# A change to a kernel

A Trainium2 kernel in Tile. Each change is traced through the code before it is run; then its result is given, and at the end why.

## The inputs

From the reference program:

~~~python
D_MODEL = 1024
BATCH = 1
SEQ = 256
DEPTH = 2
CTX_LEN = 256
GRID_W = 64
HEAD_DIM = 64
ROPE_BASE = 10000.0
Q_BLOCK = 128
EPS = 1e-6
N_MOD = 9
N_BRANCH = 4
BRANCH_W = D_MODEL // 2
A_Q_HEADS = BRANCH_W // HEAD_DIM
A_KV_HEADS = 2
A_GROUP = A_Q_HEADS // A_KV_HEADS
B_CH = BRANCH_W
CONV_W = 31
C_HEADS = BRANCH_W // (2 * HEAD_DIM)
C_V_DIM = 2 * HEAD_DIM
D_GROUPS = 4
D_GROUP_CH = BRANCH_W // D_GROUPS
D_FF = 256 * ((8 * D_MODEL // 3 + 255) // 256)
ATTN_SCALE = HEAD_DIM ** -0.5
IN_SIZES = (A_Q_HEADS * HEAD_DIM, A_KV_HEADS * HEAD_DIM, A_KV_HEADS * HEAD_DIM,
            2 * B_CH,
            C_HEADS * 2 * HEAD_DIM, C_HEADS * 2 * HEAD_DIM, C_HEADS * C_V_DIM,
            D_GROUPS * D_GROUP_CH,
            N_BRANCH * D_MODEL)
IN_COLS = sum(IN_SIZES)
kernel_name = 'hybrid_prefix_dit_block'
_drawn_inputs = setup_inputs
def setup_inputs(seed: int = 0) -> dict:
    key = jax.random.key(seed)
    ks = jax.random.split(key, 21)
    def nrm(k, shape, scale):
        return jax.random.normal(k, shape, jnp.float32) * scale
    return {
        'x': nrm(ks[0], (BATCH, SEQ, D_MODEL), 1.0),
        'c': nrm(ks[1], (BATCH, D_MODEL), 1.0),
        'ctx': nrm(ks[2], (BATCH, CTX_LEN, D_MODEL), 1.0),
        'c_ctx': nrm(ks[3], (D_MODEL,), 1.0),
        'ada_w': nrm(ks[4], (DEPTH, D_MODEL, N_MOD * D_MODEL), 0.5 * D_MODEL ** -0.5),
        'ada_b': nrm(ks[5], (DEPTH, N_MOD * D_MODEL), 0.01),
        'norm_g': 1.0 + nrm(ks[6], (DEPTH, 3, D_MODEL), 0.02),
        'ffn_w1': nrm(ks[7], (DEPTH, 2, D_MODEL, D_FF), D_MODEL ** -0.5),
        'ffn_w3': nrm(ks[8], (DEPTH, 2, D_MODEL, D_FF), D_MODEL ** -0.5),
        'ffn_w2': nrm(ks[9], (DEPTH, 2, D_FF, D_MODEL), D_FF ** -0.5),
        'w_in': nrm(ks[10], (DEPTH, D_MODEL, IN_COLS), D_MODEL ** -0.5),
        'qk_norm_a': 1.0 + nrm(ks[11], (DEPTH, 2, HEAD_DIM), 0.02),
        'conv_w': nrm(ks[12], (DEPTH, CONV_W, B_CH), CONV_W ** -0.5),
        'conv_b': nrm(ks[13], (DEPTH, B_CH), 0.01),
        'conv_ln_g': 1.0 + nrm(ks[14], (DEPTH, B_CH), 0.02),
        'conv_ln_b': nrm(ks[15], (DEPTH, B_CH), 0.01),
        'diff_lam': nrm(ks[16], (DEPTH, 4, HEAD_DIM), 0.1),
        'diff_subln_g': 1.0 + nrm(ks[17], (DEPTH, C_V_DIM), 0.02),
        'w_branch': nrm(ks[18], (DEPTH, N_BRANCH, BRANCH_W, D_MODEL), BRANCH_W ** -0.5),
        'w_out': nrm(ks[19], (DEPTH, D_MODEL, D_MODEL), D_MODEL ** -0.5),
        'final_g': 1.0 + nrm(ks[20], (D_MODEL,), 0.02),
    }
def setup_inputs(seed=0):
    import zlib
    import numpy as np
    out = dict(_drawn_inputs(seed))
    spreads = {}
    factors = {'ada_b': 3.831,
     'norm_g': 6.366,
     'qk_norm_a': 8.0,
     'conv_b': 30.493,
     'conv_ln_g': 31.728,
     'conv_ln_b': 60.013,
     'diff_lam': 3.535,
     'diff_subln_g': 27.154,
     'final_g': 8.793}
    for name, (base, spread) in spreads.items():
        noise = np.random.default_rng([zlib.crc32(name.encode()), seed]).standard_normal(out[name].shape)
        drawn = base * np.exp(spread * noise) if base else spread * noise
        out[name] = jnp.asarray(drawn.astype(out[name].dtype))
    for name, factor in factors.items():
        out[name] = (out[name] * factor).astype(out[name].dtype)
    return out
~~~

## The kernel

This version passes the check below. Parts that the changes do not touch are left out, as marked.

~~~python
import math
from contextlib import ExitStack, nullcontext
import numpy as np
import concourse.bacc as bacc
import concourse.bass as bass
import concourse.tile as tile
from concourse import mybir
from concourse.bass_utils import run_bass_kernel_spmd
F32 = mybir.dt.float32
F32R = mybir.dt.float32r
AF = mybir.ActivationFunctionType
ALU = mybir.AluOpType
AX = mybir.AxisListType
E = mybir.EngineType
PSUM = bass.MemoryType.PSUM
L, D, FF = 2, 1024, 2816
DB, FB = D // 128, FF // 128
T = 256
EPS = 1e-6
A_Q, A_K, A_V, B_A, B_G, C_Q, C_K, C_V, D_U, GATE = (
    0, 512, 640, 768, 1280, 1792, 2304, 2816, 3328, 3840)
TAPS = 31
PAD = 15
LAT, CTX, ALL = slice(0, T), slice(T, 2 * T), slice(0, 2 * T)
# ... lines 25 to 31 stand in the diff
    for _n, _w in (("ada_b", 72), ("norm_g", 24), ("conv_w", 4 * TAPS), ("conv_b", 4), ("ln_g", 4),
                   ("ln_b", 4), ("qk_g", 2), ("sub_g", 1)):
        SMALL[_n, _l] = (_at, _w)
        _at += _w
SMALL["final_g"] = (_at, 8)
SMALL["cond"] = (_at + 8, 16)
# ... lines 38 to 45 stand in the diff
EARLY = CONSTS["cos"][0]
def constants():
    out = np.zeros((128, N_CONST), np.float32)
    def put(name, a):
        o, w = CONSTS[name]
        out[:, o:o + w] = a
    put("ones", np.ones((128, 128)))
    put("ident", np.eye(128))
    t = np.arange(T)
    inv = 10000.0 ** (-np.arange(0, 32, 2) / 32)
    row, col = (t // 64)[:, None] * inv, (t % 64)[:, None] * inv
    ang = np.tile(np.concatenate([row, row, col, col], axis=1).T, (2, 1))
    sign = np.where((np.arange(128) % 32) < 16, -1.0, 1.0)[:, None]
    put("cos", np.cos(ang))
    put("sin", np.sin(ang) * sign)
# ... lines 61 to 74 stand in the diff
def spread(main, *sides):
    total, at = sum(c for c, _ in main), 0.0
    done = [0] * len(sides)
    for c, step in main:
        step()
        at += c
        for i, side in enumerate(sides):
            upto = min(len(side), int(len(side) * at / total + 1e-6))
            for f in side[done[i]:upto]:
                f()
            done[i] = upto
def stepped(steps, costs):
    return [(c, lambda: next(steps)) for c in costs]
def both(t):
    return t[:, 0], t[:, 1]
class Chunk:
    def __init__(self, hi, lo):
        self.hi, self.lo = hi, lo
    def __getitem__(self, k):
        return self.hi[:, k], self.lo[:, k]
    def wide(self, k):
        return tuple(t[:, k:k + 4].rearrange("p a b -> p (a b)") for t in (self.hi, self.lo))
class Build:
# ... lines 98 to 100 left out
        self.after = self.region = None
# ... lines 102 to 105 left out
        self.wp = pool("wp", bufs=3)
        self.tmp = pool("tmp", bufs=2)
        self.ps = pool("ps", bufs=1, space=PSUM)
# ... lines 109 to 126 left out
    def cst(self, name):
        o, w = CONSTS[name]
        return self.const[:, o:o + w] if o < EARLY else self.late[:, o - EARLY:o - EARLY + w]
    def temp(self, name, n=512):
        return self.tmp.tile([128, n], F32, tag="t", name=name, bufs=4)
    def held(self, name, n=512):
        return self.tmp.tile([128, n], F32, tag="held", name=name, bufs=2)
    def acc(self, name):
        return self.ps.tile([128, 512], F32, tag="acc", name=name, bufs=2)
    def pair(self, name):
        return self.ps.tile([128, 512], F32, tag="pair", name=name, bufs=2)
    def aux(self, name):
        return self.ps.tile([128, 512], F32, tag="aux", name=name, bufs=4)
    def raw(self, desc, pool=None, tag="raw", bufs=3, soon=True):
# ... lines 141 to 146 left out
    def cut(self, r, low="vector", pool=None, bufs=3, into=None):
        i = len(self.order)
        with self.tc.high_priority():
            if into is None:
                hi, lo = ((pool or self.wp).tile([128, 8, 128], F32R, tag=n, name=f"{n}{i}", bufs=bufs) for n in ("hi", "lo"))
            else:
                hi, lo = (t.rearrange("p (a b) -> p a b", a=8) for t in into)
            hv, lv = (t.rearrange("p a b -> p (a b)") for t in (hi, lo))
            self.nc.scalar.activation(out=hv, in_=r, func=AF.Copy)
            getattr(self.nc, low).tensor_tensor(out=lv, in0=r, in1=hv.bitcast(F32), op=ALU.subtract)
        return Chunk(hi, lo)
    def chunk(self, desc):
        return self.cut(self.raw(desc))
    def columns(self, name, idx, cols):
        return [(name, idx, np.arange(128 * k, 128 * k + 128), cols) for k in range(8)]
    def column(self, name, idx, cols):
        return self.chunk(self.columns(name, idx, cols))
    def mm3(self, out, w, x, start, stop):
        mm = self.nc.tensor.matmul
        mm(out, w[0], x[0], start=start, stop=False)
        mm(out, w[0], x[1], start=False, stop=False)
        mm(out, w[1], x[0], start=False, stop=stop)
    def mm_pair(self, out, w, k, start, stop):
        mm = self.nc.tensor.matmul
        mm(out, w[0], self.nh[:, k], start=start, stop=False)
        mm(out[:, CTX], w[1], self.nh[:, k, LAT], start=False, stop=stop)
    def mm_ahead(self, out, w, k):
        mm = self.nc.tensor.matmul
        x = self.ahead_h[:, k, 0:T + 2]
        mm(out[:, 0:T + 2], w[0], x, start=k == 0, stop=False)
        mm(out[:, LAT], w[0], self.nl[:, k, CTX], start=False, stop=False)
        mm(out[:, 0:T + 2], w[1], x, start=False, stop=k == DB - 1)
    def split(self, hi, lo, src, scale=1.0):
        nc = self.nc
        nc.scalar.activation(out=hi, in_=src, func=AF.Copy, scale=scale)
        if scale == 1.0:
            nc.vector.tensor_tensor(out=lo, in0=src, in1=hi.bitcast(F32), op=ALU.subtract)
        else:
            nc.vector.scalar_tensor_tensor(out=lo, in0=src, scalar=scale, in1=hi.bitcast(F32), op0=ALU.mult,
                                           op1=ALU.subtract)
    def n(self, k, cols):
        return self.nh[:, k, cols], self.nl[:, k, cols]
    def start(self, pool):
        nc, d = self.nc, self.d
        first = [(f"p{n}_{i}", f"ffn_w{n}", i) for i in (0, 1) for n in (1, 3)]
        raw, columns, ready, banks = [], [], [], {}
        def load_group(gi):
            i = len(self.order)
            rows = [(np.arange(128 * k, 128 * k + 128),
# ... lines 196 to 202 left out
        def load_column():
            _, name, i = first[len(columns)]
# ... lines 205 to 234 left out
                nc.tensor.matmul(spin[:, 0:128], self.cst("ones") if w is None else w,
                                 self.cst("ident") if x is None else x, start=True, stop=True)
# ... lines 237 to 256 left out
            ready.append(Chunk(*(pool.tile([128, 8, 128], F32R, tag=n, name=f"{n}f{i}", bufs=4) for n in ("hi", "lo"))))
# ... lines 258 to 315 left out
    def ada(self, l, m, pool):
        nc = self.nc
        raw, st, ahead = [], {}, 4
# ... lines 319 to 322 left out
        def step(k):
            if k == 0:
                st["ps"] = self.aux(f"ada{l}{m}")
            for g in range(4):
                nc.tensor.matmul(st["ps"][32 * g:32 * g + 32, 0:256], self.st[:, k, :], raw[k][:, 256 * g:256 * g + 256],
                                 start=k == 0, stop=k == DB - 1)
            if k + ahead < DB:
                load(k + ahead)
# ... lines 331 to 337 left out
    def ada_rows(self, l, ms, cond, products):
        nc = self.nc
        nc.sync.dma_start(out=cond, in_=self.cond)
        def step(m, b):
            r = self.raw([("ada_w.T", (l,), m * D + 128 * b + np.arange(128), np.arange(D))])
            for s in range(2):
                nc.vector.scalar_tensor_tensor(out=products[:, s], in0=r, scalar=1.0, in1=cond[:, s], op0=ALU.mult,
                                               op1=ALU.mult, accum_out=self.mod[l][:, m * DB + b, s:s + 1])
            if b == DB - 1:
                self.modulated(l, m, self.mod[l][:, m * DB:(m + 1) * DB, :])
        return [lambda m=m, b=b: step(m, b) for m in ms for b in range(DB)]
    def modulated(self, l, m, x, blocks=slice(0, DB)):
# ... lines 350 to 352 left out
        wide = lambda a: a[:, blocks].unsqueeze(2).broadcast_to([128, n, 2])
# ... lines 354 to 373 left out
        ps = self.aux(f"{name}_ps")
# ... lines 375 to 377 left out
            nc.tensor.transpose(ps[:, 128 * i:128 * i + 128], x[:, 128 * i:128 * i + 128], self.cst("ident"))
# ... lines 379 to 385 left out
        def turn(ps=ps):
            for i in range(nt):
                nc.tensor.transpose(ps[:, 128 * i:128 * i + 128], w[:, 128 * i:128 * i + 128], self.cst("ident"))
            return ps[:, 0:n]
        return turn
    def norm_parts(self, l, which, s, r, pooled=()):
# ... lines 392 to 398 left out
        def start(b):
            t[b] = self.temp(f"nt{b}", T)
            scale, shift = mods(b)
# ... lines 402 to 420 left out
    def norm(self, l, which, s, r):
        pooled = (3, 6)
        start, high, low = self.norm_parts(l, which, s, r, pooled)
        def step(i):
            if i - 2 in pooled:
                low(i - 2)
            if i < DB:
                start(i)
            if 0 <= i - 1 < DB:
                high(i - 1)
            if i >= 2 and i - 2 not in pooled:
                low(i - 2)
# ... lines 433 to 457 left out
    def close(self, l, m, last, block, n, x, w, h0s, closing, ready=(), early=0):
# ... lines 459 to 475 left out
        split = lambda low="vector": self.first.append(self.cut(raws.pop(0), low))
# ... lines 477 to 488 left out
        steps = self.norm(l2, which, 0, r)
# ... lines 490 to 501 left out
        self.after, self.level = self.context(l2, which, split, len(raws)), not early
    def close_alone(self, l, m, last, block, n, x, h0s, closing, ready):
# ... lines 504 to 511 left out
        split = lambda: self.first.append(self.cut(raws.pop(0)))
        split()
        for b in last:
# ... lines 515 to 517 left out
            add = self.epilogue(l, m, b, p, LAT, h0s.get(b))
# ... lines 519 to 556 left out
    def ahead(self, l, which, b, between=lambda: None):
        i = 3 * which * DB + b
        scale, h, hi = self.mod[l][:, i + DB, 0:1], self.h[:, b, LAT], self.ahead_h[:, b, 0:T]
# ... lines 560 to 566 left out
        hi, lo = (self.ahead_h[:, :, T + c] for c in (0, 1))
        self.nc.scalar.activation(out=hi, in_=v, func=AF.Copy)
        self.nc.vector.tensor_tensor(out=lo, in0=v, in1=hi.bitcast(F32), op=ALU.subtract)
    def context(self, l, which, split, more):
# ... lines 571 to 575 left out
        def norm():
# ... lines 577 to 654 left out
    def ffn_last(self, l, j):
        nc = self.nc
        with self.tc.tile_pool(name=f"ffn{l}{j}", bufs=1) as pool:
# ... lines 658 to 705 left out
                    nc.tensor.transpose(p[:, 128 * b:128 * b + 128], block(b), self.cst("ident"))
# ... lines 707 to 723 left out
            acc = {(t, f): self.aux(f"y{t}{f}") for t in range(2) for f in range(2)}
            chunks = {}
            def chunk(k):
                raw = self.raw([("ffn_w2", (l, j), np.arange(128 * k, 128 * k + 128), np.arange(128 * b, 128 * b + 128))
                                for b in range(DB)])
                kept = both(pool.tile([128, 2, D], F32R, name=f"w2_{k}")) if FB - late <= k < FB - 3 else None
                chunks[k] = self.cut(raw, into=kept)
            def down(k, t, f):
                wh, wl = chunks[k].wide(4 * f)
                xh, xl = (g[:, k, 128 * t:128 * t + 128] for g in (gh, gl))
                p = acc[t, f]
# ... lines 735 to 739 left out
            def residual(t, c, i):
                f = c.start // 512
                y, p = ht[t][:, c], acc[t, f][:, c.start - 512 * f:c.stop - 512 * f]
                v = self.temp(f"v{t}{i}", c.stop - c.start)
                nc.vector.tensor_tensor(out=v, in0=p, in1=gate[:, c], op=ALU.mult)
                nc.vector.tensor_tensor(out=y, in0=v, in1=y, op=ALU.add)
                nc.scalar.activation(out=v, in_=y, func=AF.Square, accum_out=sums[:, 4 * t + i:4 * t + i + 1])
            def factor(t, n):
                r = root[:, t:t + 1]
                nc.vector.tensor_reduce(out=r, in_=sums[:, 4 * t:4 * t + n], axis=AX.X, op=ALU.add)
                nc.scalar.activation(out=r, in_=r, func=AF.Sqrt, scale=1.0 / D, bias=self.eps)
# ... lines 751 to 754 left out
            cut = lambda f, n=512: slice(512 * f, 512 * f + n)
            for k in range(FB - late):
                chunk(k)
# ... lines 758 to 760 left out
            for k in range(FB - late, FB):
                chunk(k)
# ... lines 763 to 778 left out
            quarters = (slice(512, 768), slice(768, 1024))
            for i, c in enumerate(quarters):
                residual(1, c, 1 + i)
            r = factor(1, 3)
            nc.scalar.activation(out=early_gain, in_=early_gain, func=AF.Copy, scale=r)
# ... lines 784 to 787 left out
    def lambdas(self):
        nc = self.nc
        raw, prod = self.temp("lamraw", 512), self.temp("lamprod", 256)
# ... lines 791 to 794 left out
        for l, lam in enumerate(self.lam):
            init = lambda_init(l)
            nc.vector.tensor_reduce(out=lam[:, 0:2], in_=pv[:, 2 * l:2 * l + 2], axis=AX.X, op=ALU.add)
            nc.scalar.activation(out=lam[:, 0:2], in_=lam[:, 0:2], func=AF.Exp)
            nc.vector.tensor_tensor(out=lam[:, 2:3], in0=lam[:, 1:2], in1=lam[:, 0:1], op=ALU.subtract)
            nc.vector.tensor_scalar(out=lam[:, 2:3], in0=lam[:, 2:3], scalar1=-init, scalar2=None, op0=ALU.add)
            nc.vector.tensor_scalar(out=lam[:, 3:4], in0=self.sm("sub_g", l), scalar1=1.0 - init, scalar2=None,
                                    op0=ALU.mult)
    def mixing_first(self, l):
        return [self.columns("w_in", (l,), np.arange(c, c + 128)) for c in (A_K, A_V, B_G)]
    def mixing(self, l, closing):
        nc = self.nc
        S = 2 if l == 0 else 1
        streams = (0, 1)[:S]
        w = T * S
        cols = slice(0, w)
        with self.tc.tile_pool(name=f"mix{l}", bufs=2) as mp:
            tl = lambda tag, name, bufs, shape=(128, 512), dt=F32: mp.tile(list(shape), dt, tag=tag, name=name,
                                                                            bufs=bufs)
            bank = [self.acc]
            early = {"ak": self.pair("ak"), "av": self.pair("av"), "bg0": self.acc("bg0")}
            self.late = mp.tile([128, N_CONST - EARLY], F32, name="late", bufs=1)
            self.halves(list(early.values()), (512, 512, w))
            nc.sync.dma_start(out=self.late, in_=self.d["late"])
            z = [self.h[:, m, cols] for m in range(DB)] if S == 2 else [[self.h[:, 2 * t + f] for f in (0, 1)] for t in (0, 1)]
            self.park(cols)
            y = {}
            def y_tiles(br, i):
                if (br, i) not in y:
                    y[br, i] = (tl("yh", f"yh{br}{i}", 8, (128, w), F32R), tl("yl", f"yl{br}{i}", 8, (128, w), F32R))
                return y[br, i]
            def win(base, n, name, columns=None):
                if name in early:
                    return early[name]
                wk = self.column("w_in", (l,), np.arange(base, base + 128) if columns is None else columns)
                p = bank[0](name)
# ... lines 831 to 836 stand in the diff
            conv_out = [tl(f"cv{i}", f"cv{i}", 1, (128, S, T)) for i in range(4)]
            pads, half = {}, {}
            def b_gate(i):
                p = win(B_G + 128 * i, w, f"bg{i}")
                half[i] = self.temp(f"bth{i}")
                nc.scalar.activation(out=half[i][:, 0:w], in_=p[:, 0:w], func=AF.Tanh, scale=0.5)
            def b_value(i):
                p = win(B_A + 128 * i, w, f"ba{i}")
                yp = tl("yp", f"yp{i}", 2, (128, S, T + 2 * PAD))
                nc.gpsimd.memset(yp[:, :, 0:PAD], 0.0)
                nc.gpsimd.memset(yp[:, :, PAD + T:], 0.0)
                nc.vector.scalar_tensor_tensor(out=yp[:, :, PAD:PAD + T],
                                               in0=half[i][:, 0:w].rearrange("p (s t) -> p s t", t=T), scalar=1.0,
                                               in1=p[:, 0:w].rearrange("p (s t) -> p s t", t=T),
                                               op0=ALU.add, op1=ALU.mult)
                pads[i] = yp
            def taps(i, k0, k1):
                o, yp = conv_out[i], pads[i]
                for k in range(k0, k1):
                    x, wk = yp[:, :, k:k + T], cw[:, i, k:k + 1]
                    if k == 0:
                        nc.vector.tensor_scalar(out=o, in0=x, scalar1=wk, scalar2=self.sm("conv_b", l)[:, i:i + 1],
                                                op0=ALU.mult, op1=ALU.add)
                    else:
                        nc.vector.scalar_tensor_tensor(out=o, in0=x, scalar=wk, in1=o, op0=ALU.mult, op1=ALU.add)
            cn = {}
            def conv_sum():
                s = cn["sum"] = tl("yp", "cs", 2, (128, S, T + 2 * PAD))[:, :, 0:T]
                nc.vector.tensor_tensor(out=s, in0=conv_out[0], in1=conv_out[1], op=ALU.add)
                for i in (2, 3):
                    nc.vector.tensor_tensor(out=s, in0=s, in1=conv_out[i], op=ALU.add)
            def conv_mean():
                o = [t.rearrange("p s t -> p (s t)") for t in conv_out]
                ps = self.aux("cmean")
                nc.tensor.matmul(ps[:, 0:w].rearrange("p (s t) -> p s t", t=T), self.cst("ones"), cn["sum"], start=True,
                                 stop=True)
                s2 = self.held("cs2")
                for i in range(4):
                    nc.vector.scalar_tensor_tensor(out=o[i], in0=ps[:, 0:w], scalar=-1.0 / 512, in1=o[i],
                                                   op0=ALU.mult, op1=ALU.add)
                    if i == 0:
                        nc.scalar.activation(out=s2[:, 0:w], in_=o[i], func=AF.Square)
                    else:
                        q = self.temp(f"csq{i}")
                        nc.scalar.activation(out=q[:, 0:w], in_=o[i], func=AF.Square)
                        nc.vector.tensor_tensor(out=s2[:, 0:w], in0=s2[:, 0:w], in1=q[:, 0:w], op=ALU.add)
                cn["s2"] = s2
            def conv_rstd():
                cn["r"] = self.rstd(cn["s2"][:, 0:w], w, 512, f"cln{l}")
            def conv_turn():
                cn["r"] = cn["r"]()
            def conv_norm(i):
                o = conv_out[i].rearrange("p s t -> p (s t)")
                nc.vector.tensor_tensor(out=o, in0=o, in1=cn["r"], op=ALU.mult)
                nc.gpsimd.tensor_scalar(out=o, in0=o, scalar1=self.sm("ln_g", l)[:, i:i + 1],
                                        scalar2=self.sm("ln_b", l)[:, i:i + 1], op0=ALU.mult, op1=ALU.add)
                t = self.temp(f"cth{i}")
                nc.scalar.activation(out=t[:, 0:w], in_=o, func=AF.Tanh, scale=0.5)
# ... lines 895 to 935 stand in the diff
                nc.vector.tensor_tensor(out=t[:, LAT], in0=t[:, LAT], in1=self.cst("cos"), op=ALU.mult)
                nc.vector.tensor_tensor(out=rot, in0=rot, in1=self.cst("sin"), op=ALU.mult)
                nc.vector.tensor_tensor(out=t[:, LAT], in0=t[:, LAT], in1=rot, op=ALU.add)
            HALF = ((slice(0, 64), slice(64, 128)), (slice(64, 128), slice(0, 64)))
            def stack_q(t, n, name):
                out = []
                for a, (own, other) in enumerate(HALF):
                    sq = tl("sq", f"{name}{a}", 4, (128, w), F32R)
                    nc.scalar.activation(out=sq[own, 0:n], in_=t[own, 0:n], func=AF.Copy)
                    nc.vector.tensor_tensor(out=sq[other, 0:n], in0=t[own, 0:n], in1=sq[own, 0:n].bitcast(F32),
                                            op=ALU.subtract)
                    out.append(sq)
                return out
            def stack_k(t, name):
                out = []
                for a, (own, other) in enumerate(HALF):
                    kh, kl = both(tl("kk", f"{name}{a}", 3, (128, 2, 512), F32R))
                    for dst in (own, other):
                        nc.scalar.activation(out=kh[dst], in_=t[own], func=AF.Copy)
                    nc.vector.tensor_tensor(out=kl[own], in0=t[own], in1=kh[own].bitcast(F32), op=ALU.subtract)
                    if S == 2:
                        nc.vector.tensor_copy(out=kl[other], in_=kl[own].bitcast(F32))
                    else:
                        nc.scalar.activation(out=kl[other], in_=kl[own].bitcast(F32), func=AF.Copy)
                    out.append((kh, kl))
                return out
            def qk_normed(p, n, g, name):
                t, s = self.held(f"{name}t"), self.temp(f"{name}s")
                nc.scalar.activation(out=t[:, 0:n], in_=p[:, 0:n], func=AF.Copy)
# ... lines 965 to 972 left out
            def scores(sq, kt, qt, name):
                keys = ALL if qt < 2 else CTX
                nk = keys.stop - keys.start
                qs = slice(128 * qt, 128 * qt + 128)
                p = self.aux(f"s{name}")
                nc.tensor.matmul(p[:, 0:nk], sq[:, qs], kt[0][:, keys], start=True, stop=False)
                nc.tensor.matmul(p[:, 0:nk], sq[:, qs], kt[1][:, keys], start=False, stop=True)
                st = tl("stat", f"st{name}", 4, (128, 16))[:, 0:2]
                nc.vector.tensor_reduce(out=st[:, 0:1], in_=p[:, 0:nk], axis=AX.X, op=ALU.max, negate=True)
                e = tl("e", f"e{name}", 4)
# ... lines 983 to 986 left out
            def scaled(e, nk, by):
                nc.scalar.activation(out=e[:, 0:nk], in_=e[:, 0:nk], func=AF.Copy, scale=by)
            def turned(e, nk, name):
                p = self.aux(f"tp{name}")
                for k in range(nk // 128):
                    nc.tensor.transpose(p[:, 128 * k:128 * k + 128], e[:, 128 * k:128 * k + 128], self.cst("ident"))
                t = tl("pt", f"pt{name}", 4)
                nc.scalar.activation(out=t[:, 0:nk], in_=p[:, 0:nk], func=AF.Copy)
                return t
            va = tl("va", "va", 1, (128, 4, 128))
            qg = tl("qg", "qg", 1, (128, 64))[:, 0:1]
            nc.vector.tensor_scalar(out=qg, in0=self.sm("qk_g", l)[:, 0:1], scalar1=0.125, scalar2=None, op0=ALU.mult)
            ak, aq, ae, at = [], {}, {}, {}
            def a_k():
                turn = qk_normed(win(A_K, 512, "ak"), 512, self.sm("qk_g", l)[:, 1:2], f"ak{l}")
                return lambda: ak.extend(stack_k(turn(), "ak"))
            def a_v():
                p = win(A_V, 512, "av")
                t = self.temp("avt")
                nc.scalar.activation(out=t, in_=p, func=AF.Copy)
                tp = self.aux("avp")
                for k in range(4):
                    nc.tensor.transpose(tp[:, 128 * k:128 * k + 128], t[:, 128 * k:128 * k + 128], self.cst("ident"))
                nc.scalar.activation(out=va.rearrange("p a b -> p (a b)"), in_=tp, func=AF.Copy)
            def a_q(j):
                aq[j] = qk_normed(win(None, w, f"aq{j}", a_cols(j)), w, qg, f"aq{l}{j}")
            def a_q_turn(j):
# ... lines 1014 to 1021 left out
            def a_values(j, qt):
                yh, yl = y_tiles(0, j)
                o = self.aux(f"ao{j}{qt}")
# ... lines 1025 to 1029 left out
                qs = slice(128 * qt, 128 * qt + 128)
                self.split(yh[:, qs], yl[:, qs], o[:, 0:128])
            vc = tl("vc", "vc", 1, (128, 4, 512))
            lam = self.lam[l]
            cvp, cq, ck, ce, ct, co, cr = [], {}, {}, {}, {}, {}, {}
            def c_v(k2):
                if k2 == 0:
                    cvp.extend([self.acc("cv0"), self.acc("cv1"), self.pair("cv2"), self.pair("cv3")])
                ch = self.chunk([("w_in", (l,), np.arange(128 * k, 128 * k + 128),
                                  np.arange(C_V + 128 * m, C_V + 128 * m + 128)) for k in (k2, k2 + 1) for m in range(4)])
                for k in (k2, k2 + 1):
                    wh, wl = ch.wide(4 * (k - k2))
                    for t in range(4):
                        nh, nl = self.n(k, slice(128 * t, 128 * t + 128))
# ... lines 1044 to 1046 left out
                if k2 == DB - 2:
                    for t in range(4):
                        nc.scalar.activation(out=vc[:, t], in_=cvp[t], func=AF.Copy)
            def c_q(h):
                p = win(C_Q + 128 * h, w, f"cq{h}")
                t = self.held(f"cqt{h}")
                nc.scalar.activation(out=t[:, 0:w], in_=p[:, 0:w], func=AF.Copy, scale=0.125)
                rope(t)
                cq[h] = stack_q(t, w, f"cq{h}")
            def c_k(h):
                p = win(C_K + 128 * h, 512, f"ck{h}")
                t = self.held(f"ckt{h}")
                nc.scalar.activation(out=t, in_=p, func=AF.Copy)
                rope(t)
                ck[h] = stack_k(t, f"ck{h}")
            def c_scores(h, qt):
# ... lines 1063 to 1066 left out
                nc.vector.scalar_tensor_tensor(out=e0[:, 0:nk], in0=e0[:, 0:nk], scalar=s0[:, 1:2], in1=e1[:, 0:nk],
                                               op0=ALU.mult, op1=ALU.add)
                ce[h, qt] = e0, nk
            def c_turn(h, qt):
                ct[h, qt] = turned(*ce[h, qt], f"c{h}{qt}")
            def c_values(h, qt):
                s = qt // 2
                if qt == 0:
                    co[h] = self.held(f"oc{h}")
                oc = co[h]
                n, k0 = (4, 0) if s == 0 else (2, 2)
                o = self.aux(f"co{h}{qt}")
# ... lines 1079 to 1081 left out
                nc.scalar.activation(out=oc[:, 128 * qt:128 * qt + 128], in_=o[:, 0:128], func=AF.Copy)
            def c_norm(h, qt):
                if qt == 2 * S - 1:
                    oc, q = co[h], self.temp(f"oq{h}")
                    nc.scalar.activation(out=q[:, 0:w], in_=oc[:, 0:w], func=AF.Square)
                    cr[h] = self.rstd(q[:, 0:w], w, 128, f"cs{l}{h}")
            def c_out(h, qt):
                if qt == 2 * S - 1:
                    oc = co[h][:, 0:w]
                    nc.vector.scalar_tensor_tensor(out=oc, in0=oc, scalar=lam[:, 3:4], in1=cr[h](), op0=ALU.mult,
                                                   op1=ALU.mult)
                    self.split(*y_tiles(2, h), oc)
            gates = {}
            def gate(br, m):
                p = win(GATE + br * D + 128 * m, w, f"g{br}{m}")
# ... lines 1097 to 1103 stand in the diff
                    p = self.pair(f"b{br}{m}")
                    for k in range(4):
                        self.mm3(p[:, 0:w], ch[(m - m2) * 4 + k], y[br, k], k == 0, k == 3)
                    t = z[m] if first else self.temp(f"bt{br}{m}", w)
                    nc.vector.scalar_tensor_tensor(out=t, in0=gates[br, m], scalar=1.0, in1=p[:, 0:w], op0=ALU.add,
                                                   op1=ALU.mult)
                    if not first:
                        (nc.vector if br == 1 and m == DB - 1 else nc.gpsimd).tensor_tensor(out=z[m], in0=t, in1=z[m],
                                                                                           op=ALU.add)
            def finish(ms):
                for m in ms:
                    self.split(self.nh[:, m, cols], self.nl[:, m, cols], z[m], 0.5)
            def merge(br, first=False, last=False):
                out = [(8, lambda m=m: gate(br, m)) for m in range(3)]
                for m2 in range(0, DB, 2):
                    out.append((8, lambda m2=m2: branch(br, m2, first)))
                    out += [(8, lambda m=m: gate(br, m)) for m in (m2 + 3, m2 + 4) if m < DB]
# ... lines 1121 to 1132 stand in the diff
                c = GATE + br * D + 512 * f
                ch = self.chunk([("w_in", (l,), np.arange(128 * k, 128 * k + 128), np.arange(c + 128 * m, c + 128 * m + 128))
                                 for k in (k2, k2 + 1) for m in range(4)])
                for t, p in enumerate(gates[br, f]):
                    for k in (k2, k2 + 1):
                        mm3_rows(p, self.n(k, rows_of(t)), ch.wide(4 * (k - k2)), k == 0, k == DB - 1)
                if k2 == DB - 2:
                    for t, p in enumerate(gates[br, f]):
# ... lines 1141 to 1147 stand in the diff
                for t in (0, 1):
                    p = self.pair(f"b{br}{f}{t}")
                    for k in range(4):
                        mm3_rows(p, [v[:, rows_of(t)] for v in y[br, k]], ch[k // 2].wide(4 * (k % 2)), k == 0, k == 3)
                    o = z[t][f] if first else self.temp(f"bt{br}{f}{t}")
                    nc.vector.scalar_tensor_tensor(out=o, in0=gates[br, f][t], scalar=1.0, in1=p, op0=ALU.add, op1=ALU.mult)
                    if not first:
                        (nc.vector if br == 1 and f == 1 else nc.gpsimd).tensor_tensor(out=z[t][f], in0=o, in1=z[t][f],
                                                                                        op=ALU.add)
            def merge_rows(br, first=False):
                out = []
                for f in (0, 1):
                    out += [(8, lambda f=f, k2=k2: gate_rows(br, f, k2)) for k2 in range(0, DB, 2)]
                    out.append((16, lambda f=f: branch_rows(br, f, first)))
                return out
            def turn_rows(m2):
                p = self.aux(f"zt{m2}")
                v = p.rearrange("p (m t) -> p m t", m=2)
                for m in (m2, m2 + 1):
                    for t in (0, 1):
                        nc.tensor.transpose(v[:, m - m2, rows_of(t)], z[t][m // 4][:, 128 * (m % 4):128 * (m % 4) + 128],
                                            self.cst("ident"))
                self.split(self.nh[:, m2:m2 + 2, LAT], self.nl[:, m2:m2 + 2, LAT], v, 0.5)
            h0, columns = {}, {}
            last = tuple(range(DB - 1 - S, DB))
            def block(b, k):
                if b not in columns:
                    columns[b] = self.column("w_out", (l,), np.arange(128 * b, 128 * b + 128))
                return columns[b][k]
            def fetch(b):
                h0[b] = tl("pt", f"h0{b}", 4)
# ... lines 1179 to 1183 left out
            def two_out():
                for b in (0, 1):
                    fetch(b)
                half = [self.project(l, 5, b, block, DB, mixed, w, h0[b], per=6) for b in (0, 1)]
                for _ in (0, 1):
                    for steps in half:
                        next(steps)
            pairs = [(j, qt) for j in range(4) for qt in range(2 * S)]
            n = len(pairs)
            def lagged(stages, extra):
                side = []
                lag = max(d for d, _ in stages)
                for i in range(n + lag):
                    side += extra.get(i, [])
                    for d, f in stages:
                        if 0 <= i - d < n:
                            side.append(lambda f=f, a=pairs[i - d]: f(*a))
                return side
            per = 2 * S
            side_a = lagged([(2, a_values), (1, a_turn), (0, a_scores)],
                            {per * j - d: [lambda f=f, j=j: f(j)] for j in range(1, 4) for d, f in ((2, a_q), (1, a_q_turn))})
            side_c = lagged([(3, c_out), (2, c_values), (2, c_norm), (1, c_turn), (0, c_scores)],
                            {per * h - 1: [lambda h=h: c_q(h), lambda h=h: c_k(h)] for h in range(1, 4)})
            conv = [lambda i=i, k=k: taps(i, k, min(k + 3, TAPS)) for i in range(4) for k in range(0, TAPS, 3)]
            nconv = len(conv) // 4
            conv_tail = [conv_sum, conv_mean, conv_rstd, conv_turn] + [lambda i=i: conv_norm(i) for i in range(4)]
            turn = a_k()
            a_v()
            b_gate(0)
            b_value(0)
            turn()
            for k in range(0, DB, 2):
                c_v(k)
            a_q(0)
# ... lines 1218 to 1245 stand in the diff
            def cut_first(i):
                if i == 0:
                    into = both(tl("vc", "first0", 1, (128, 2, D), F32R))
                else:
                    into = [tl("kk", f"first{i}{c}", 3, (128, 2, 512), F32R).rearrange("p a b -> p (a b)") for c in (0, 1)]
                ready.append(self.cut(self.raw(closing[2][i]), into=into))
            if S == 2:
                main = merge(1, last=True)
                main.append((16, two_out))
                main += [(8, lambda b=b: out_proj(b)) for b in range(2, last[0])]
                main[-2:-2] = [(0, lambda: cut_first(0))]
                main.append((0, lambda: cut_first(1)))
                spread(main)
# ... lines 1259 to 1261 left out
            else:
                self.ahead_h = tl("ahead", "ahead", 1, (128, DB, T + 64), F32R)
                self.ahead_shift(1, 2)
                ada = self.ada(1, 8, mp)
                main = [f for _, f in merge(1)]
                between = {2: ada[0:2], 4: [lambda: cut_first(0)], 6: ada[2:4], 8: [lambda: turn_rows(0), lambda: turn_rows(2)],
                           9: [lambda: cut_first(1)]}
                for i, f in enumerate(main):
                    for g in between.get(i, ()):
# ... lines 1271 to 1276 left out
                half = [self.project(l, 5, b, block, DB, mixed, w, h0[b], per=4) for b in (0, 1)]
# ... lines 1278 to 1303 left out
def small_params(a):
    out = np.zeros((128, N_SMALL), np.float32)
    def put(key, v):
        o, w = SMALL[key]
        out[:, o:o + w] = v
    fm = lambda v: v.reshape(-1, 128).T
    for l in range(L):
        put(("ada_b", l), fm(a["ada_b"][l]))
        put(("norm_g", l), fm(a["norm_g"][l].reshape(-1)))
        put(("conv_w", l), a["conv_w"][l].reshape(TAPS, 4, 128).transpose(2, 1, 0).reshape(128, -1))
        put(("conv_b", l), fm(a["conv_b"][l]))
        put(("ln_g", l), fm(a["conv_ln_g"][l]))
        put(("ln_b", l), fm(a["conv_ln_b"][l]))
        put(("qk_g", l), np.concatenate([a["qk_norm_a"][l], a["qk_norm_a"][l]], axis=1).T)
        put(("sub_g", l), a["diff_subln_g"][l][:, None])
    put("final_g", fm(a["final_g"]))
    put("cond", np.stack([a["c"][0].reshape(8, 128).T, a["c_ctx"].reshape(8, 128).T], axis=2).reshape(128, 16))
    return out
def kernel(**inputs):
# ... lines 1323 to 1325 left out
    arrays = {
        "h0": np.ascontiguousarray(np.concatenate([fm(a["x"][0]), fm(a["ctx"][0])], axis=2)),
# ... lines 1328 to 1342 left out
    for i, desc in enumerate(b.order):
        at = 0
        for name, idx, rows, cols in desc:
            m = a[name[:-2]][idx].T if name.endswith(".T") else a[name][idx]
            if rows[-1] - rows[0] == len(rows) - 1:
                part = m[rows[0]:rows[-1] + 1][:, cols]
# ... lines 1349 to 1356 left out
~~~

## The check

Each version is built for the chip and then run in the instruction-level simulator with its race detector on. The run must end, and the outputs must be finite and agree with the reference within bounds. A version can fail by a data race, a semaphore race, a deadlock, NaN or inf, wrong values, a read of memory that it has not written, or a refusal by the build. The simulator fills memory that was never written with NaN and refuses most reads of bytes that still belong to an earlier tile. Tile gives a tile its slot at its first write; tiles of one tag take their slots in the order in which the code first writes them, while other ready work may be reordered; a deadlock over slots is found when the kernel is built.

## Change 1, to the kernel above

~~~diff
--- before.py
+++ after.py
@@ -25,7 +25,6 @@
 N_CHUNKS = L * ((2 * 3 * DB * FB + DB * 62 + 16 * DB + 64) // 8 + 72)
 def a_cols(j):
     return np.concatenate([np.arange(64 * j, 64 * j + 64), np.arange(256 + 64 * j, 256 + 64 * j + 64)])
-MIRRORED = np.concatenate([np.arange(64), [64], 128 - np.arange(1, 64)])
 SMALL = {}
 _at = 0
 for _l in range(L):
@@ -38,8 +37,8 @@
 N_SMALL = _at + 24
 CONSTS = {}
 _at = 0
-for _n, _w in (("ones", 128), ("ident", 128), ("cos", T), ("sin", T), ("chan", 192),
-               ("ce", 128), ("se", 128), ("co", 128), ("so", 128)):
+for _n, _w in (("ones", 128), ("ident", 128), ("cos", T), ("sin", T), ("cc", 128), ("cs", 128),
+               ("te", 128), ("to", 128)):
     CONSTS[_n] = (_at, _w)
     _at += _w
 N_CONST = _at
@@ -61,14 +60,11 @@
     k = np.arange(128)
     th = 2 * np.pi * np.outer(k, k) / 128
     norm = 1.0 / math.sqrt(T * 128)
-    put("chan", np.concatenate([np.cos(th)[:, 0:64], np.sin(th)[:, 0:64], np.cos(th)[:, 64:65], np.zeros((128, 63))],
-                               axis=1) * norm)
-    te = 2 * np.pi * np.outer(k, 2 * k) / T
-    to = 2 * np.pi * np.outer(k, 2 * k + 1) / T
-    put("ce", np.cos(te))
-    put("se", -np.sin(te))
-    put("co", np.cos(to))
-    put("so", -np.sin(to))
+    put("cc", np.cos(th) * norm)
+    put("cs", np.sin(th) * norm)
+    even, odd = (2 * np.pi * np.outer(k, 2 * np.arange(64) + e) / T for e in (0, 1))
+    put("te", np.concatenate([np.cos(even), np.cos(np.pi * k)[:, None], np.sin(even)[:, 1:]], axis=1))
+    put("to", np.concatenate([np.cos(odd), np.sin(odd)], axis=1))
     return out
 def lambda_init(l):
     return 0.8 - 0.6 * math.exp(-0.3 * l)
@@ -831,6 +827,12 @@
                 for k in range(DB):
                     self.mm3(p[:, 0:n], wk[k], self.n(k, slice(0, n)), k == 0, k == DB - 1)
                 return p
+            def mm3_rows(out, x, w, start, stop):
+                mm = nc.tensor.matmul
+                mm(out, x[0], w[0], start=start, stop=False)
+                mm(out, x[0], w[1], start=False, stop=False)
+                mm(out, x[1], w[0], start=False, stop=stop)
+            rows_of = lambda t: slice(128 * t, 128 * t + 128)
             cw = tl("cw", "cw", 1, (128, 4 * TAPS + 4))[:, 0:4 * TAPS].rearrange("p (i k) -> p i k", k=TAPS)
             nc.vector.tensor_scalar(out=cw, in0=self.sm("conv_w", l).rearrange("p (i k) -> p i k", k=TAPS),
                                     scalar1=0.5, scalar2=None, op0=ALU.mult)
@@ -895,41 +897,41 @@
                 nc.vector.scalar_tensor_tensor(out=o, in0=t[:, 0:w], scalar=1.0, in1=o, op0=ALU.add, op1=ALU.mult)
                 yh, yl = y_tiles(1, i)
                 self.split(yh, yl, o, 0.5)
-            fsd, fab = {}, {}
-            def f_columns(g):
-                p = win(D_U + 128 * g, w, f"du{g}")
-                u = self.temp(f"u{g}")
-                nc.scalar.activation(out=u[:, 0:w], in_=p[:, 0:w], func=AF.Copy)
-                uv = u[:, 0:w].rearrange("p (s e t) -> p s e t", e=2, t=128)
-                sd = tl("e", f"sd{g}", 4, (128, S, 2, 128))
-                nc.vector.tensor_tensor(out=sd[:, :, 0], in0=uv[:, :, 0], in1=uv[:, :, 1], op=ALU.add)
-                nc.vector.tensor_tensor(out=sd[:, :, 1], in0=uv[:, :, 0], in1=uv[:, :, 1], op=ALU.subtract)
-                fsd[g] = sd
+            u, fpq = [], {}
+            def f_columns(k2):
+                if k2 == 0:
+                    u.extend(p(f"du{i}") for i, p in enumerate([self.acc, self.acc, self.pair, self.pair][-2 * S:]))
+                ch = self.chunk([("w_in", (l,), np.arange(128 * k, 128 * k + 128), np.arange(c, c + 128))
+                                 for k in (k2, k2 + 1) for c in range(D_U, D_U + 512, 128)])
+                for i, p in enumerate(u):
+                    for k in (k2, k2 + 1):
+                        mm3_rows(p, self.n(k, rows_of(i)), ch.wide(4 * (k - k2)), k == 0, k == DB - 1)
+                    if k2 == DB - 2 and i % 2:
+                        v = self.temp(f"u{i}")
+                        nc.scalar.activation(out=v, in_=u[i - 1], func=AF.Copy)
+                        for e, op in enumerate((ALU.add, ALU.subtract)):
+                            nc.vector.tensor_tensor(out=self.h[:, 3 + i + e], in0=v, in1=p, op=op)
+            def f_tokens(g):
+                q = self.aux(f"fa{g}")
+                for s in range(S):
+                    for e, name in enumerate(("te", "to")):
+                        nc.tensor.matmul(q[:, 256 * s + e:256 * s + 256:2], self.h[:, 4 + 2 * s + e, 128 * g:128 * g + 128],
+                                         self.cst(name), start=True, stop=True)
+                fpq[g] = tl("pt", f"pq{g}", 4)
+                nc.scalar.activation(out=fpq[g][:, 0:w], in_=q[:, 0:w], func=AF.Copy)
             def f_channels(g):
-                for s in range(S):
-                    q = self.aux(f"fa{g}{s}")
-                    for e in range(2):
-                        nc.tensor.matmul(q[:, 256 * e:256 * e + 129], fsd[g][:, s, e], self.cst("chan")[:, 0:129],
-                                         start=True, stop=True)
-                    a = tl("pt", f"ab{g}{s}", 4, (128, 2, 2, 128))
-                    v = q.rearrange("p (e f) -> p e f", e=2)
-                    copy = lambda out, x, by: nc.scalar.activation(out=out, in_=x, func=AF.Copy, scale=by)
-                    copy(a[:, :, :, 0:64], v[:, :, 0:128].rearrange("p e (c f) -> p e c f", c=2), 1.0)
-                    copy(a[:, :, 0, 65:128], v[:, :, 1:64], 1.0)
-                    copy(a[:, :, 0, 64:65], v[:, :, 128:129], 1.0)
-                    copy(a[:, :, 1, 64:128], v[:, :, 64:128], -1.0)
-                    fab[g, s] = a
-            def f_tokens(g):
-                o = self.aux(f"fo{g}")
-                for s in range(S):
-                    for e, (cn_, sn_) in enumerate((("ce", "se"), ("co", "so"))):
-                        v = o[:, 256 * s + 128 * e:256 * s + 128 * e + 128]
-                        nc.tensor.matmul(v, fab[g, s][:, e, 0], self.cst(cn_), start=True, stop=False)
-                        nc.tensor.matmul(v, fab[g, s][:, e, 1], self.cst(sn_), start=False, stop=True)
+                by = lambda a: a.rearrange("p (s r) -> p s r", r=T)
+                o, pq = self.aux(f"fo{g}"), by(fpq[g][:, 0:w])
+                ov = by(o[:, 0:w])
+                nc.tensor.matmul(ov[:, :, 0:129], self.cst("cc"), pq[:, :, 0:129], start=True, stop=True)
+                nc.tensor.matmul(ov[:, :, 129:T], self.cst("cs"), pq[:, :, 129:T], start=True, stop=True)
+                sine, f = (by(self.temp(f"f{n}{g}")[:, 0:w]) for n in ("s", "t"))
+                nc.scalar.activation(out=sine[:, :, 1:128], in_=ov[:, :, 129:T], func=AF.Copy)
+                nc.scalar.activation(out=f[:, :, 0:129:128], in_=ov[:, :, 0:129:128], func=AF.Copy)
+                nc.vector.tensor_tensor(out=f[:, :, 1:128], in0=ov[:, :, 1:128], in1=sine[:, :, 1:128], op=ALU.subtract)
+                nc.vector.tensor_tensor(out=f[:, :, 255:128:-1], in0=ov[:, :, 1:128], in1=sine[:, :, 1:128], op=ALU.add)
                 yh, yl = y_tiles(3, g)
-                src = o[:, 0:w].rearrange("p (s e r) -> p s r e", s=S, e=2)
-                form = lambda a: a.rearrange("p (s r e) -> p s r e", s=S, e=2)
-                self.split(form(yh), form(yl), src)
+                self.split(by(yh), by(yl), f)
             def rope(t):
                 rot = self.temp("rot", T)
                 nc.vector.stream_shuffle(out=rot, in_=t[:, LAT], mask=[(i + 16) % 32 for i in range(32)])
@@ -1097,7 +1099,7 @@
                 gates[br, m] = tl("gate", f"gt{br}{m}", 3, (128, w))
                 nc.scalar.activation(out=gates[br, m], in_=p[:, 0:w], func=AF.Tanh, scale=0.5)
             def branch(br, m2, first):
-                rows = lambda k: a_cols(k) if br == 0 else 128 * k + (MIRRORED if br == 3 else np.arange(128))
+                rows = lambda k: a_cols(k) if br == 0 else 128 * k + np.arange(128)
                 ch = self.chunk([("w_branch", (l, br), rows(k), np.arange(128 * m, 128 * m + 128))
                                  for m in (m2, m2 + 1) for k in range(4)])
                 for m in (m2, m2 + 1):
@@ -1121,12 +1123,6 @@
                     if last and m2 >= 4:
                         out.append((0, lambda m2=m2: finish(range(6) if m2 == 4 else (m2, m2 + 1))))
                 return out
-            def mm3_rows(out, x, w, start, stop):
-                mm = nc.tensor.matmul
-                mm(out, x[0], w[0], start=start, stop=False)
-                mm(out, x[0], w[1], start=False, stop=False)
-                mm(out, x[1], w[0], start=False, stop=stop)
-            rows_of = lambda t: slice(128 * t, 128 * t + 128)
             def gate_rows(br, f, k2):
                 if k2 == 0:
                     gates[br, f] = [self.acc(f"g{br}{f}{t}") for t in (0, 1)]
@@ -1141,7 +1137,7 @@
                         g = gates[br, f][t] = tl("gate", f"gt{br}{f}{t}", 4)
                         nc.scalar.activation(out=g, in_=p, func=AF.Tanh, scale=0.5)
             def branch_rows(br, f, first):
-                rows = lambda k: a_cols(k) if br == 0 else 128 * k + (MIRRORED if br == 3 else np.arange(128))
+                rows = lambda k: a_cols(k) if br == 0 else 128 * k + np.arange(128)
                 c = 512 * f
                 ch = [self.chunk([("w_branch", (l, br), rows(k), np.arange(c + 128 * m, c + 128 * m + 128))
                                   for k in (k2, k2 + 1) for m in range(4)]) for k2 in (0, 2)]
@@ -1218,28 +1214,28 @@
             b_gate(1)
             a_q_turn(0)
             b_value(1)
-            def four(g, between):
-                def step():
-                    f_channels(g)
-                    between()
-                    f_tokens(g)
-                return (8 + 4 * S if S == 2 else 20, step)
             def b_block(i):
                 return [(8, lambda: b_gate(i)), (8, lambda: b_value(i))]
             if S == 1:
                 merge = merge_rows
             gates_first = merge(3, first=True)
-            if S == 2:
-                cover = [lambda g=g: f_columns(g + 1) for g in range(3)] + [gates_first.pop(0)[1]]
-            else:
+            if S == 1:
                 bank[0] = self.pair
-                steps = [gates_first.pop(0)[1] for _ in range(4)]
-                cover = [lambda g=g: (f_columns(g + 1), steps[g]()) for g in range(3)] + [steps[3]]
+            fourier = [(8, lambda k2=k2: f_columns(k2)) for k2 in range(0, DB, 2)]
+            fourier += [gates_first.pop(0) for _ in range(3 - S)]
+            def two_groups(g, cover):
+                def step():
+                    for f in (lambda: f_tokens(g), lambda: f_tokens(g + 1), cover, lambda: f_channels(g),
+                              lambda: f_channels(g + 1)):
+                        f()
+                return (8 + 4 * S, step)
+            fourier += [two_groups(g, gates_first.pop(0)[1]) for g in (0, 2)]
+            gates_first[0:0] = b_block(2) if S == 2 else []
+            if S == 1:
                 gates_first.insert(2, gates_first.pop(0))
-            fourier = [(8, lambda: f_columns(0))] + [four(g, cover[g]) for g in range(4)]
             at1, at2 = 2 * nconv + 2, 3 * nconv
-            spread(fourier + gates_first[:6] + b_block(2) + gates_first[6:] + [(8, lambda: c_q(0)), (8, lambda: c_k(0))],
-                   side_a, conv[:at1])
+            gates_first += [] if S == 2 else b_block(2)
+            spread(fourier + gates_first + [(8, lambda: c_q(0)), (8, lambda: c_k(0))], side_a, conv[:at1])
             spread(b_block(3) + merge(0), side_c, conv[at1:at2])
             spread(merge(2), conv[at2:] + conv_tail)
             ready = []
~~~

### Trace

1. The hunks, in order.
 - `MIRRORED` is deleted.
 - `CONSTS` swaps `chan/ce/se/co/so` for `cc/cs/te/to`, and `constants()` refills them.
 - `mm3_rows` and `rows_of` move up, unchanged.
 - `f_columns` now takes k2. It holds `u` in acc and pair banks over four calls, and writes `self.h[:, 4..7]` through a temp of tag `t`. `f_tokens` writes an aux bank and a `pt` tile. `f_channels` writes an aux bank, two temps and `y_tiles(3, g)`.
 - `branch` and `branch_rows` drop the mirrored rows.
 - The schedule becomes four `f_columns` steps, some gates and two `two_groups` steps. `b_block(2)` moves.

2. Constants. The late part was 256+256+192+512 = 1216 columns and is now 512+512 = 1024, so `late` shrinks. `te` is 64 cosines, one column cos(πk) and 63 sines, which is 128 wide. `to` is 64+64 = 128. Each fits its entry.

3. Is the transform still right? With `self.h` even = first half + second half and odd = the difference, `q[:, 256*s+e:256*s+256:2]` puts column j at 2j+e. Even columns 0..63 give cos of 0,2..126 at those positions. Column 64 gives frequency 128 at position 128, and columns 65..127 give sin of f at 128+f. Odd column 64+j lands at 129+2j, which is 128+(2j+1), the sine of 2j+1. So 0:129 holds cosines and 129:256 holds sines 1..127. The channel matmuls then give cos·cos at f and sin·sin at f. The real part is the difference at f in 1..127 and the sum at 256-f. `255:128:-1` covers 255 down to 129, 127 elements, matching `1:128`. Channel order is now natural, so plain `128 * k + np.arange(128)` rows match. The values hold.

4. PSUM flags. Two `start=True` matmuls hit disjoint columns of one bank. The Trainium skill's PSUM page says that the flag clears bits over the bank and leaves data alone. Each group is one matmul, so no partial sum is lost. In `f_columns` each bank has one group over k = 0..7, with `start` only at k=0. The add and subtract in `f_channels` take one PSUM input (`ov`) and one SBUF input (`sine`), which is legal for VectorE. In `f_columns`, `v` is in SBUF and `p` in PSUM, also legal.

5. Who else uses `self.h[:, 4..7]`? For S=2 these are `z[4..7]`, first written by `branch(3, 4, True)`, which needs every `y[3, k]` and so follows all `f_tokens` reads. For S=1, z uses blocks 0..3 only and the scratch is 4 and 5. `park` stands ahead of both. Its body is left out, but any access it makes is a tracked dependency.

6. Does taps get a missing `pads[2]`? nconv is 11 and at1 is 24, so items 22 and 23 use it. For S=1 the total is 72+64+16+16 = 168. `b_value(2)` runs in the step that brings the count to 152, and int(24*152/168) = 21, so items 22 and 23 come later. For S=2 it runs halfway. There, `yp2` is first written while item 10, the last tap of `yp0`, stands later in the code. That tap reads `yp0`, `conv_out[0]` and `cw`, which is written earlier, so it can be scheduled ahead and free the slot. No cycle there.

7. Now the bank holding for l=0, S=2. `u.extend(...)` takes `[self.acc, self.acc, self.pair, self.pair][-4:]`, all four. `acc` has `bufs=2`, so du0 and du1 own both acc slots from `f_columns(0)` to `f_columns(6)`. The steps are separate entries of `fourier`, so `spread` can put side work between them. Does any side work ask for an acc bank?

8. The main costs are 32 for columns, 8 for one gate, 32 for two groups, 16 for `b_block(2)`, 72 for nine remaining merge items and 16 for `c_q` and `c_k`: 176. `side_a` has 16 pairs × 3 = 48 plus 6 extras = 54 items. With per=4, `a_q(1)` sits at key 2. The items are: 0 scores, 1 turn, 2 scores, 3 `a_q(1)`. After step 1, int(54*8/176) = 2. After step 2, int(54*16/176) = 4. So `a_q(1)` is emitted after `f_columns(2)` and before `f_columns(4)`.

9. `a_q(1)` calls `win(None, w, "aq1", ...)`. The name is not in `early`, so `p = bank[0](name)` is an acc tile, as bank[0] is `self.acc` when S=2. Its first matmul waits for du0 or du1 to be released. Can those be released while aq1 waits? The matmuls of `f_columns(4)` and `(6)` can be scheduled ahead: the aq1 chunk keeps one of three `hi`/`lo` slots, leaving two. The accumulation itself is not the blocker.

10. The release of du0 also needs its reader, `nc.scalar.activation(out=v, in_=u[i - 1], ...)` with `v = self.temp("u1")`, tag `t`. `a_q(1)` goes through `qk_normed`, which takes `t, s = self.held(...), self.temp(...)`, so `s` is also tag `t`, and the copy into `t` reads `p`. The lines that write `s` are left out; with `p` copied to `t` as the printed source, `s` is the scratch of that norm, so its write follows aq1's matmuls. `s` is written in the code before `u1`, and tiles of a tag get first writes in code order, even with free slots among the four.

11. The chain closes: aq1's matmul waits for an acc slot, held by du0; du0 waits for the copy into `u1`; `u1` waits for the first write of `s`; `s` waits for aq1's result. Du1 does not help, since its readers are the add and subtract that need `v`.

12. Does S=1 repeat it? `bank[0] = self.pair`, and `[-2:]` gives du0 and du1 both pair slots. With per=2, `a_q(1)` is item 0 of 30, and int(30*8/168) = 1 emits it after `f_columns(0)`. It asks for pair while both are held, and `v` again comes later in tag `t`. The same cycle arises.

13. The `two_groups` steps: two `pq` tiles of four `pt` slots, with cover work on gate tiles and short-lived aux banks, and no side work inside. In `f_channels`, `sine` is written before `f`, both from finished PSUM. These close.

14. Weighing: the arithmetic, operands and memory reads hold. The held accumulator banks with `a_q(1)` in between, tied through tag `t`, form a cycle met while building layer 0. The residual doubt is the unprinted write of `s`. The forecast is a slot deadlock at build.

Verdict before the run: it deadlocks (chance of passing: 24 in 100).

### Result

The version deadlocked.

~~~text
DeadlockException: Deadlock detected!
Tile aq1_3722 (needed by I-3723, InstMatmult from kernel.py::162) is waiting for a slot of tag 'acc' of pool 'ps' (bufs=2); all of that tag's slots are held by du0_3599, du1_3600.
Tile hi157_4144 (needed by I-4146, InstActivation from kernel.py::151) is waiting for a slot of tag 'hi' of pool 'wp' (bufs=3); all of that tag's slots are held by hi152_3718, hi155_3913, hi156_3998.
Tile raw159_4371 (needed by I-4372, InstDMACopy from kernel.py::141) is waiting for a slot of tag 'raw' of pool 'wp' (bufs=3); all of that tag's slots are held by raw156_4142, raw157_4201, raw158_4314.
Tile cs_6919 (needed by I-6920, InstTensorTensor from kernel.py::867) is waiting for a slot of tag 'yp' of pool 'mix0' (bufs=2); all of that tag's slots are held by yp2_4402, yp3_5380.
If the tiles on a line above must be live at the same time, raise bufs= for their tag or give some of them another tag.
  line 1334, in kernel: with tile.TileContext(nc) as tc, ExitStack() as es:
~~~

## Trying a fix

Steps 8 to 11 found this: `aq1_3722` waits for `acc`, both slots held by `du0_3599` and `du1_3600`, whose release needs the later `t` tile `u1`. A repair must keep side work out of the four `f_columns` calls. One step does that for both layers, including step 12's pair banks.

~~~diff
--- before.py
+++ after.py
@@ -1222,5 +1222,5 @@
             if S == 1:
                 bank[0] = self.pair
-            fourier = [(8, lambda k2=k2: f_columns(k2)) for k2 in range(0, DB, 2)]
+            fourier = [(32, lambda: [f_columns(k2) for k2 in range(0, DB, 2)])]
             fourier += [gates_first.pop(0) for _ in range(3 - S)]
             def two_groups(g, cover):
~~~

`spread` now issues side work only after all accumulations and the copies into `u1` and `u3`, so `aq1` follows every reader of the held banks. The total stays 176 or 168, and the cut points from 32 onward stay put, so the taps keep their order behind `b_value`. No tile is added. The main risk is a fault in the `two_groups` steps or in the transform's values that the deadlock hid; their slot counts and algebra close on paper. Chance of passing: 82 in 100.

The patched version passed the check.

The pass confirms that keeping side work out from between the four `f_columns` calls removes the reported deadlock in layer 0, and that layer 1 builds as well; the patched version was not run on a chip. That a repair must keep all side work out was too strong: in the cycle of step 11 only `a_q(1)` stands between the calls and asks for the held bank. It does not isolate tag `t`: that edge rests, through step 10, on the left-out write of `s`. The patch cures the fault for the check. It gives up the interleaving, in code order, of `side_a` and `conv` items with these calls; the transform stays whole.

## Why change 1 failed

The deciding rule is the stated one: first writes within a tag keep code order, so a bank held across `spread` steps must not depend for its release on a tile that stands, in its tag, behind a tile waiting for that bank. Before the change each `f_columns(g)` took its bank through `win` and copied it out in the same call, so no side item could come between. `gate_rows` does hold `acc` across steps, but only where side work asks for `pair`, and it copies into tag `gate`.

On a chip. The build stops while the instructions are being ordered, so no program exists and nothing reaches a chip.

The trace in hindsight. The forecast was right. Steps 7 to 11 decided it, and they hold. Step 10 rested on the unprinted write of `s`; the result supports that edge without naming it. Step 12's second cycle, in layer 1 on `pair`, was never reached in the failing build, which stopped in layer 0; the same one-line patch covers both layers, so its pass does not show whether that cycle would have closed. The patched version keeps the transform lines of steps 2 to 4 and passes, which settles the values there.

To carry over. When a change makes accumulators live across several scheduled steps, work out which side items `spread` emits between the first and last step, and check whether any asks for the same bank tag. If one does, check whether a first write that waits for its result stands, in a shared tag, ahead of a first write that the release needs.
